# A change to a kernel

A Trainium2 kernel in raw Bass. Each change is traced through the code before it is run; then its result is given, and at the end why.

## The inputs

From the reference program:

~~~python
D_MODEL = 1024
BATCH = 1
SEQ = 512
DEPTH = 2
DEC_BATCH = 1
DEC_SEQ = 32
PAST_LEN = 512
CHUNK = 64
QBLK = 128
EPS = 1e-6
MLA_HEADS = 8
NOPE_DIM = 64
ROPE_DIM = 32
V_DIM = 64
Q_LORA = 384
KV_LORA = 256
ROPE_THETA = 10000.0
MLA_SCALE = (NOPE_DIM + ROPE_DIM) ** -0.5
DSA_HEADS = 8
DSA_KV_HEADS = 2
DSA_GROUP = DSA_HEADS // DSA_KV_HEADS
DSA_HEAD_DIM = 64
DSA_SCALE = DSA_HEAD_DIM ** -0.5
IDX_HEADS = 8
IDX_DIM = 64
IDX_W_SCALE = (IDX_HEADS ** -0.5) * (IDX_DIM ** -0.5)
TOPK_MAX = 256
NUM_BUCKETS = 32
MAX_DISTANCE = 128
W_A = MLA_HEADS * V_DIM
W_B = DSA_HEADS * DSA_HEAD_DIM
SPLIT_SIZES = (Q_LORA, KV_LORA, ROPE_DIM, W_A,
               W_B, DSA_KV_HEADS * DSA_HEAD_DIM, DSA_KV_HEADS * DSA_HEAD_DIM,
               IDX_HEADS * IDX_DIM, IDX_DIM, IDX_HEADS, W_B,
               D_MODEL, D_MODEL)
IN_WIDTH = sum(SPLIT_SIZES)
kernel_name = "hybrid_mla_dsa_streaming_step"
_drawn_inputs = setup_inputs
def setup_inputs(seed: int = 0) -> dict:
    key = jax.random.key(seed)
    ks = jax.random.split(key, 24)
    nrm = jax.random.normal
    f32 = jnp.float32
    H = MLA_HEADS
    return {
        "x_prompt": nrm(ks[0], (BATCH, SEQ, D_MODEL), f32),
        "x_sample": nrm(ks[1], (DEC_BATCH, DEC_SEQ, D_MODEL), f32),
        "c_prompt": nrm(ks[2], (BATCH, D_MODEL), f32),
        "c_sample": nrm(ks[3], (DEC_BATCH, D_MODEL), f32),
        "cache_ckv": nrm(ks[4], (DEPTH, DEC_BATCH, PAST_LEN, KV_LORA), f32),
        "cache_krope": nrm(ks[5], (DEPTH, DEC_BATCH, PAST_LEN, ROPE_DIM), f32),
        "cache_kb": nrm(ks[6], (DEPTH, DEC_BATCH, PAST_LEN, DSA_KV_HEADS, DSA_HEAD_DIM), f32),
        "cache_vb": nrm(ks[7], (DEPTH, DEC_BATCH, PAST_LEN, DSA_KV_HEADS, DSA_HEAD_DIM), f32),
        "cache_kidx": nrm(ks[8], (DEPTH, DEC_BATCH, PAST_LEN, IDX_DIM), f32),
        "w_ada": nrm(ks[9], (DEPTH, D_MODEL, 3 * D_MODEL), f32) * (0.5 * D_MODEL ** -0.5),
        "b_ada": nrm(ks[10], (DEPTH, 3 * D_MODEL), f32) * 0.01,
        "g_norm": 1.0 + 0.02 * nrm(ks[11], (DEPTH, D_MODEL), f32),
        "w_in": nrm(ks[12], (DEPTH, D_MODEL, IN_WIDTH), f32) * D_MODEL ** -0.5,
        "g_qnorm": 1.0 + 0.02 * nrm(ks[13], (DEPTH, Q_LORA), f32),
        "w_uq": nrm(ks[14], (DEPTH, Q_LORA, H * (NOPE_DIM + ROPE_DIM)), f32) * Q_LORA ** -0.5,
        "g_kvnorm": 1.0 + 0.02 * nrm(ks[15], (DEPTH, KV_LORA), f32),
        "w_ukv": nrm(ks[16], (DEPTH, KV_LORA, H * (NOPE_DIM + V_DIM)), f32) * KV_LORA ** -0.5,
        "w_oa": nrm(ks[17], (DEPTH, W_A, D_MODEL), f32) * W_A ** -0.5,
        "w_ob": nrm(ks[18], (DEPTH, W_B, D_MODEL), f32) * W_B ** -0.5,
        "w_out": nrm(ks[19], (DEPTH, D_MODEL, D_MODEL), f32) * D_MODEL ** -0.5,
        "rel_bias": nrm(ks[20], (NUM_BUCKETS, DSA_HEADS), f32) * 0.5,
        "g_final": 1.0 + 0.02 * nrm(ks[21], (D_MODEL,), f32),
    }
def setup_inputs(seed=0):
    import zlib
    import numpy as np
    out = dict(_drawn_inputs(seed))
    spreads = {}
    factors = {'cache_ckv': 5.827,
     'cache_krope': 8.0,
     'cache_kb': 3.404,
     'cache_vb': 2.799,
     'cache_kidx': 3.151,
     'b_ada': 4.138,
     'g_norm': 2.914,
     'g_qnorm': 8.0,
     'w_uq': 3.434,
     'g_kvnorm': 2.855,
     'rel_bias': 5.596,
     'g_final': 2.743}
    for name, (base, spread) in spreads.items():
        noise = np.random.default_rng([zlib.crc32(name.encode()), seed]).standard_normal(out[name].shape)
        drawn = base * np.exp(spread * noise) if base else spread * noise
        out[name] = __import__('jax').numpy.asarray(drawn.astype(out[name].dtype))
    for name, factor in factors.items():
        out[name] = (out[name] * factor).astype(out[name].dtype)
    return out
~~~

## The kernel

This version passes the check below. Parts that the changes do not touch are left out, as marked.

~~~python
from contextlib import ExitStack
import numpy as np
import concourse.bass as bass
from concourse import mybir
from concourse.alu_op_type import AluOpType as ALU
F32 = mybir.dt.float32
BF16 = mybir.dt.bfloat16
F32R = mybir.dt.float32r
ACT = mybir.ActivationFunctionType
AX = mybir.AxisListType
P = 128
D = 1024
TP, TS = 512, 32
NT = TP + TS
HF = NT // 2
PAST = 512
DEPTH = 2
KD = D // P
NH = 8
NOPE, ROPE, VD = 64, 32, 64
QL, KVL = 384, 256
# ... lines 22 to 25 left out
DSA_SCALE = float(HD ** -0.5)
IDX_SCALE = float((NH ** -0.5) * (HD ** -0.5))
TOPK_P, TOPK_S = TP // 4, (PAST + TS) // 4
CHUNK = 64
MASKED = 1e30
UNSEEN = -3.0e38
TAKEN = -3.4e38
CUT = -3.2e38
NQ = TP // P
DOFF, ND = 543, 672
EARLY_GB = 2
FIRST_DSA = 2 + NH * NQ
ADA_STEP = 6
RING = 3
SLOT = 1024
SPLIT = ("kx", "qi", "vb", "ga", "ckv", "cq", "gb", "qb", "kb", "ma", "mb", "wx")
# ... lines 42 to 52 left out
    for tile, before in zip(used[2:] + [("wx", 0), ("wx", 1)], used):
# ... lines 54 to 74 left out
def bank_jobs():
    j = [("kx", 0, b) for b in range(2)] + [("qi", t, b) for t in range(4) for b in range(2)]
    j += [("vb", 0, b) for b in range(2)]
# ... lines 78 to 90 stand in the diff
    s += [("dp", h, i) for h in range(NH) for i in range(NQ)]
    s += [("ds", g, 0) for g in range(2)]
    return s
# ... lines 94 to 98 left out
def half(b):
    return slice(b * HF, (b + 1) * HF)
def build(nc, A):
# ... lines 102 to 105 left out
    job_no = {j: i for i, j in enumerate(jobs)}
    steps = attention_steps()
    NS = len(steps)
    splits = [(k, n) for k, n, _, _ in tiles if k in SPLIT]
# ... lines 110 to 115 left out
    with ExitStack() as ctx:
        def sb(name, shape, dt=F32):
            return ctx.enter_context(nc.sbuf_tensor(name, shape, dt))
        def sem(name):
            return ctx.enter_context(nc.semaphore(name))
# ... lines 121 to 127 left out
        bias_s = sb("bias_s", [P, 2, NT])
        gate_a = sb("gate_a", [P, 4, NT])
        gate_b = sb("gate_b", [P, 4, NT])
        wide = sb("wide", [P, 4352 + 4096 + 2048])
        xT = wide[:, 0:4352].rearrange("p (k t) -> p k t", k=KD)
# ... lines 133 to 151 left out
        ckv = sb("ckv", [P, 2, NT])
        ck_s = sb("ck_s", [P, 2, NT])
        cv_s = sb("cv_s", [P, 5, KVL])
# ... lines 155 to 164 left out
        cq = probs
        pT = sb("pT", [P, 2, 5 * P])
        rstd = [pT[:, n, 0:NT] for n in range(2)]
        logit = sb("logit", [P, 2, NT])
        tmp = logit
        squares = sb("squares", [P, 3, NT])
        unread = squares.rearrange("p a t -> p (a t)")[:, 0:D]
        sel = {i: sb(f"sel{i}", [P, n], BF16) for i, n in ((1, 256), (2, 384), (3, 512), (4, NT))}
# ... lines 173 to 175 left out
        ones = sb("ones", [P, P])
        ident = sb("ident", [P, P])
        swap = sb("swap", [P, P])
# ... lines 179 to 184 left out
        silu_c = sb("silu_c", [P, 2, D])
# ... lines 186 to 190 left out
        mod = sb("mod", [P, 24, 2])
        amp = sb("amp", [P, KD, 2])
        eps = sb("eps", [P, 1])
# ... lines 194 to 198 left out
        ps = ctx.enter_context(nc.psum_tensor("ps", [P, 2, 512], F32))
# ... lines 200 to 202 left out
        def w(kind, n):
            return ring[:, slot_of[kind, n], :]
# ... lines 205 to 208 left out
        x_dram = nc.dram_tensor("x_between", [P, KD, NT], F32, kind="Internal").ap()
# ... lines 210 to 234 left out
        s_prod = sem("ada_products")
        s_sum = sem("ada_sums")
        s_sq = sem("first_squared")
        s_st = sem("first_summed")
        s_rt = sem("first_root")
        s_pre = sem("prelude_vector")
# ... lines 241 to 254 stand in the diff
                             ).then_inc(s_c, 16)
                for dst, src in ((relb[:, :], A["relb"]), (onehot, A["onehot"])):
                    sp.dma_start(dst, src).then_inc(s_bias_in, 16)
                for g in range(8):
# ... lines 259 to 261 left out
                    if g == 1:
                        for dst, src in ((ones[:, :], A["ones"]), (xT, A["xT"])):
                            sp.dma_start(dst, src).then_inc(s_x, 16)
# ... lines 265 to 267 left out
                for dst, src in ((b_ada[:, :], A["b_ada"][DEPTH - 1]), (g_x[:, :], A["g_x"][DEPTH - 1]),
                                 (masks_f, A["masks"]), (repeat_f, A["repeat"]),
                                 (ident[:, :], A["ident"]), (swap[:, :], A["swap"]), (rope_cos[:, :], A["cos"]), (rope_sin[:, :], A["sin"]),
                                 (g_fin[:, :], A["g_fin"])):
                    sp.dma_start(dst, src).then_inc(s_const, 16)
                sp.dma_start(x_dram, A["xT"]).then_inc(s_xout, 16)
                sp.wait_ge(s_bsb, 1)
# ... lines 275 to 280 stand in the diff
                    sp.dma_start(bias_s[TS * r:TS * r + TS, :, :], bass.AP(
                        tensor=scratch.tensor, offset=r * ND + DOFF - PAST - (TS - 1),
                        ap=[[1, TS], [4 * ND, 2], [1, NT]])).then_inc(s_btab, 16)
            @block.tensor
            def _(pe):
# ... lines 286 to 297 left out
            def _(act):
                act.wait_ge(s_c, 16)
                for g in range(2):
                    act.activation(th[:, g, :], silu_c[:, g, :], ACT.Tanh, scale=0.5).then_inc(s_tanh, 1)
# ... lines 302 to 316 stand in the diff
                        act.wait_ge(s_st, k - 2)
                    act.activation(squares[:, k % 3, :], xT[:, k, :], ACT.Square).then_inc(s_sq, 1)
                act.wait_ge(s_st, KD)
# ... lines 320 to 326 stand in the diff
            def _(pool):
# ... lines 328 to 338 stand in the diff
            def _(dve):
                chain = [0]
                def link(ins):
                    chain[0] += 1
                    ins.then_inc(s_pre, 1)
                    dve.wait_ge(s_pre, chain[0])
                link(dve.memset(eps[:, :], EPS))
                for g in range(2):
                    dve.wait_ge(s_tanh, g + 1)
                    dve.scalar_tensor_tensor(out=silu_c[:, g, :], in0=th[:, g, :], scalar=1.0, in1=silu_c[:, g, :],
                                             op0=ALU.add, op1=ALU.mult).then_inc(s_silu, 1)
# ... lines 350 to 371 left out
        s_wlo = sem("weights_lo_ready")
# ... lines 373 to 386 left out
        s_xsq = sem("x_squared")
        s_xsum = sem("x_squares_added")
        s_xst = sem("x_squares_summed")
        s_xrt = sem("x_root_taken")
        s_xin = sem("x_scaled")
        s_full = sem("bank_full")
        s_free = [sem(f"bank_free{b}") for b in range(3)]
# ... lines 394 to 401 left out
        s_sel = sem("selection_ready")
        s_gin = sem("gate_inputs_ready")
        s_gad = sem("gate_product")
        s_gat = sem("gates_ready")
# ... lines 406 to 409 left out
        s_lno = sem("latents_normed")
# ... lines 411 to 414 left out
        s_qrw = sem("rotary_queries_copied")
# ... lines 416 to 430 left out
        s_xup = sem("x_updated")
        s_vch = sem("vector_chain")
        s_ach = sem("scalar_chain")
        s_gch = sem("pool_chain")
        s_out = sem("outputs_stored")
# ... lines 436 to 458 left out
        first_of_use[NS - 2] = 2 + 2 * NH
        used_up = {}
        for n in range(24):
# ... lines 462 to 468 stand in the diff
            used_up[tile] = (s_wlo, i + 1)
# ... lines 470 to 475 stand in the diff
                def _(sp):
                    for dst, src in ((b_ada, A["b_ada"]), (g_x, A["g_x"]), (g_q, A["g_q"]), (g_kv, A["g_kv"])):
                        sp.dma_start(dst[:, :], src[layer]).then_inc(s_par, 16)
                    for n, (kind, t, p, width) in enumerate(tiles):
                        if (kind, t) == ("wx", 5):
                            sp.wait_ge(s_xout, 16)
                            for g in range(2):
                                sp.wait_ge(s_m, 8 * g + 8)
                                sp.dma_start(xT[:, 4 * g:4 * g + 4, :], x_dram[:, 4 * g:4 * g + 4, :]).then_inc(s_xld[g], 16)
# ... lines 485 to 508 left out
                def _(pe):
                    def loaded(kind, n):
                        pe.wait_ge(s_w[slot_of[kind, n]], 16 * load_no[kind, n])
                    def bank(job):
                        i = job_no[job]
                        if i >= 3:
                            pe.wait_ge(s_free[i % 3], i // 3)
                        return pj[i % 3]
# ... lines 517 to 521 left out
                    def project(job):
                        kind, t, b = job
                        pe.wait_ge(s_wlo, split_no[kind, t] + 1)
                        out = bank(job)
                        for k in range(KD):
                            last = three(out[:, 0:HF], (kind, t), k, b)
                        last.then_inc(s_full, 1)
# ... lines 529 to 594 left out
                    wt = w("uk", 0)[:, 0:1024].rearrange("p (c n) -> p c n", c=2)
                    for t in range(4):
# ... lines 597 to 600 left out
                        last.then_inc(s_full, 1)
                    loaded("uv", 0)
                    wt = w("uv", 0)[:, 0:1024].rearrange("p (c n) -> p c n", c=2)
                    for t in range(NQ):
                        out = bank(("uv", t, 0))
                        for c in range(2):
                            last = pe.matmul(out[:, :], ckv[:, c, P * t:P * t + P], wt[:, c, :],
# ... lines 608 to 635 stand in the diff
                    pe.wait_ge(s_qn, 8)
                    for h in range(NH):
                        if h % 4 == 0:
                            loaded("ukt", h // 4)
                        wt = ring[0:64, slot_of["ukt", h // 4], 0:1024].rearrange("p (h c) -> p h c", h=4)
# ... lines 641 to 708 left out
                    def values(s):
# ... lines 710 to 733 left out
                        if s == 1:
                            pe.wait_ge(s_oev, 1)
                            loaded("uvs", 0)
                            wt = w("uvs", 0)[:, 0:1024].rearrange("p (c n) -> p c n", c=2)
# ... lines 738 to 742 left out
                    for s in range(NS + 3):
                        if s < NS:
                            scores(s)
                        if 0 <= s - 2 < NS:
                            turn(s - 2)
                        if s - 3 >= 0:
# ... lines 749 to 754 stand in the diff
                        for b in range(2):
                            for a, (kind, src) in enumerate((("ya", gate_a), ("yb", gate_b))):
                                out = bank((kind, f, b))
                                for k in range(4):
                                    last = pe.matmul(out[:, 0:HF], w8("wo", f)[:, 4 * a + k, :], src[:, k, half(b)],
# ... lines 760 to 772 stand in the diff
                    def link(ins):
                        chain[0] += 1
                        ins.then_inc(s_ach, 1)
                        act.wait_ge(s_ach, chain[0])
                    def full(job):
                        i = job_no[job]
                        act.wait_ge(s_full, i + 1)
                        return pj[i % 3]
                    def free(ins, job):
                        ins.then_inc(s_free[job_no[job] % 3], 1)
# ... lines 783 to 795 left out
                    prepared = [0]
# ... lines 797 to 877 left out
                    act.activation(rstd[0].rearrange("p (b t) -> p b t", b=2), ps[:, :, 0:HF], ACT.Sqrt,
                                   bias=eps[:, :], scale=1.0 / KVL).then_inc(s_lrt, 1)
                    act.wait_ge(s_lst, 5)
                    for b in range(2):
                        last = act.activation(rstd[1][:, half(b)], pt[b][:, 0:HF], ACT.Sqrt,
                                              bias=eps[:, :], scale=1.0 / QL)
# ... lines 884 to 891 left out
                    act.wait_ge(s_out, 16)
                    for t in range(4):
                        src = full(("uk", t, 0))
                        act.activation(k_mla[0:64, 2 * t, :], src[0:64, :], ACT.Copy)
                        act.activation(k_mla[0:64, 2 * t + 1, :], src[64:128, :], ACT.Copy).then_inc(s_kv, 1)
                        act.wait_ge(s_kv, t + 1)
                        act.sem_inc(s_free[job_no["uk", t, 0] % 3], 1)
                    for t in range(NQ):
                        act.activation(v_mla[:, t, :], full(("uv", t, 0))[:, :], ACT.Copy).then_inc(s_kv, 1)
# ... lines 901 to 906 stand in the diff
                            act.activation(q_mla[0:64, 2 * t, half(b)], src[0:64, 0:HF], ACT.Copy)
# ... lines 908 to 919 stand in the diff
                    act.activation(qa_s[:, :, :].rearrange("p c n -> p (c n)"), po[:, :], ACT.Copy).then_inc(s_qac, 1)
                    def exp(s):
                        kind, h, i = steps[s]
# ... lines 923 to 925 left out
                        if kind[0] == "m":
# ... lines 927 to 931 left out
                            scale = 1.0
                        else:
                            src, scale = logit[:, s % 2, 0:n], -1.0
                        act.activation(dst, src, ACT.Exp, bias=negmax[:, s % 4:s % 4 + 1], scale=scale,
                                       accum_out=total[:, s % 4:s % 4 + 1]).then_inc(s_exp, 1)
# ... lines 937 to 953 left out
                    def project_out(job):
# ... lines 955 to 958 left out
                        if kind in ("qb", "kb"):
                            sparse_in[0] += 1
                            if kind == "qb":
                                end = HF if b == 0 else TP - HF
                                dst = reverse(qb[:, t, 0:TP], b * HF, b * HF + end)
                                ins = act.activation(dst, src[:, 0:end], ACT.Copy, scale=-DSA_SCALE)
                                if b:
                                    ins = act.activation(reverse(qb[:, t, TP:NT], 0, TS), src[:, end:HF], ACT.Copy,
                                                         scale=-DSA_SCALE)
# ... lines 968 to 971 left out
                        else:
                            merge_in[0] += 1
                            th = th_a if kind == "ma" else th_b
                            act.activation(th[:, t, half(b)], src, ACT.Tanh, scale=0.5).then_inc(s_mth, 1)
                            act.wait_ge(s_mth, merge_in[0])
                        act.sem_inc(s_free[job_no[job] % 3], 1)
                    for s in range(NS + 2):
# ... lines 979 to 982 left out
                        for job in fill_at.get(s - 1, ()):
                            filler(job)
                    for f in range(8):
# ... lines 986 to 1002 stand in the diff
                    def link(ins):
                        chain[0] += 1
                        ins.then_inc(s_vch, 1)
                        dve.wait_ge(s_vch, chain[0])
                    def full(job):
                        i = job_no[job]
                        dve.wait_ge(s_full, i + 1)
                        return pj[i % 3]
                    def free(ins, job):
                        ins.then_inc(s_free[job_no[job] % 3], 1)
# ... lines 1013 to 1047 left out
                    for n, (i, h) in enumerate(isteps):
# ... lines 1049 to 1052 left out
                        acc = widx[i][0:m, :]
                        weight = wi[0:m, i, h:h + 1]
                        if h == 0:
                            dve.tensor_scalar(acc, src, weight, None, ALU.mult).then_inc(s_iac, 1)
                        else:
                            dve.scalar_tensor_tensor(out=acc, in0=src, scalar=weight, in1=acc,
                                                     op0=ALU.mult, op1=ALU.add).then_inc(s_iac, 1)
# ... lines 1060 to 1074 stand in the diff
                        last = dve.scalar_tensor_tensor(out=ckv[:, c, :], in0=ckv[:, c, :], scalar=g_kv[:, c:c + 1],
                                                        in1=rstd[0], op0=ALU.mult, op1=ALU.mult)
                    last.then_inc(s_lno, 1)
                    link(dve.reciprocal(rstd[1], rstd[1]))
                    for c in range(3):
# ... lines 1080 to 1086 stand in the diff
                            job = ("uqs", r, b)
                            dve.wait_ge(s_qrw, 2 * r + b + 1)
                            dve.tensor_tensor(rope1[:, :], pT[:, r, half(b)], rope_cos[:, half(b)], ALU.mult)
                            link(dve.tensor_tensor(rope2[:, :], full(job)[:, 0:HF], rope_sin[:, half(b)], ALU.mult))
                            dve.sem_inc(s_free[job_no[job] % 3], 1)
                            for j in range(4):
                                rows = slice(32 * j, 32 * j + 32)
                                last = dve.tensor_tensor(q_mla[64:96, 4 * r + j, half(b)], rope1[rows, :], rope2[rows, :],
# ... lines 1095 to 1100 stand in the diff
                        n = P * (i + 1)
                        mx = negmax[:, s % 4:s % 4 + 1]
                        if kind == "ms":
                            ins = dve.tensor_reduce(mx, ps[:, :, 0:HF], AX.XY, ALU.max, negate=True)
                        elif kind == "mp":
                            ins = dve.tensor_reduce(mx, ps[:, s % 2, 0:n], AX.X, ALU.max, negate=True)
                        elif kind == "dp":
                            if h == 0 and i == 0:
                                dve.wait_ge(s_btab, 80)
                                dve.wait_ge(s_gat, 16)
# ... lines 1111 to 1159 left out
                    def adaptive(n, g):
                        if g == 0:
                            dve.wait_ge(s_w[slot_of["ada", n]], 16 * load_no["ada", n])
                        dve.tensor_tensor_reduce(unread, w("ada", n)[:, 0:D], silu_c[:, g, :],
                                                 1.0, 0.0, ALU.mult, ALU.add, mod[:, n, g:g + 1]).then_inc(s_ada, 1)
                        dve.wait_ge(s_ada, 2 * n + g + 1)
                    for s in range(NS + 4):
                        if s - 4 in ends:
                            outputs(s - 4)
                        if s - 4 == 1:
                            sample_outputs()
                        if s < NS:
# ... lines 1172 to 1177 stand in the diff
                    for g in range(2):
                        last = dve.scalar_tensor_tensor(out=mod[:, 16:24, g], in0=mod[:, 16:24, g], scalar=0.5,
                                                        in1=b_ada[:, 16:24], op0=ALU.mult, op1=ALU.add)
                    link(last)
                    link(dve.tensor_scalar(mod[:, 16:24, :], mod[:, 16:24, :], 0.5, None, ALU.mult))
                    dve.wait_ge(s_mth, 32)
                    for f in range(8):
                        for b in range(2):
# ... lines 1186 to 1190 left out
                            dve.sem_inc(s_free[job_no[jb] % 3], 1)
                            dve.wait_ge(s_free[job_no[ja] % 3], job_no[ja] // 3 + 1)
                            if f:
                                dve.wait_ge(s_mlo, 2 * f + b - 1)
# ... lines 1195 to 1226 stand in the diff
                    split = [0]
                    def rest(count=1):
                        for _ in range(count):
                            n = split[0]
                            split[0] += 1
                            pool.wait_ge(s_whi, n + 1)
# ... lines 1233 to 1240 stand in the diff
                    rest(2)
                    pool.wait_ge(s_wlo, 3)
                    pool.wait_ge(s_cache, 16 * 7)
# ... lines 1244 to 1246 left out
                    pool.tensor_copy(kr_s[64:96, TP:NT], kr[64:96, TP:NT]).then_inc(s_kxc, 1)
# ... lines 1248 to 1250 left out
                    def gate(gt, t, b):
# ... lines 1252 to 1254 left out
                        th, v = tmp[:, k % 2, 0:HF], tmp[:, k % 2, HF:NT]
                        pool.tensor_tensor(th, th, v, ALU.mult).then_inc(s_gad, 1)
                        pool.wait_ge(s_gad, k + 1)
                        pool.tensor_tensor(gt[:, t, half(b)], th, v, ALU.add).then_inc(s_gat, 1)
                    for t in range(4):
                        for b in range(2):
                            gate(gate_a, t, b)
                        rest()
                    rest(5)
                    for t in range(EARLY_GB):
# ... lines 1265 to 1278 stand in the diff
                            gate(gate_b, t, b)
                        rest()
                    rest(5)
                    pool.wait_ge(s_qkb, 10)
                    pool.tensor_copy(kb_s[:, TP:NT], kb[:, TP:NT]).then_inc(s_gch, 1)
                    pool.tensor_copy(qb_s[:, :].rearrange("p (a q) -> p a q", a=4), qb[:, :, TP:NT]).then_inc(s_gch, 1)
# ... lines 1285 to 1294 left out
        with nc.Block() as block:
            @block.vector
            def _(dve):
# ... lines 1298 to 1301 left out
            def _(sp):
# ... lines 1303 to 1312 left out
def _constants():
# ... lines 1314 to 1322 left out
    return {
# ... lines 1324 to 1326 left out
        "repeat": np.tile(np.eye(TS)[::-1], (1, 4)).astype(np.float32),
        "cos": np.tile(np.concatenate([cos, cos]), (4, 1)).astype(np.float32),
        "sin": np.tile(np.concatenate([-sin, sin]), (4, 1)).astype(np.float32),
# ... lines 1330 to 1334 left out
def _weights(l, w_ada, w_in, w_uq, w_ukv, w_oa, w_ob, w_out):
# ... lines 1336 to 1339 left out
    uk = ukv[:, :, 0:NOPE].reshape(KVL, NH * NOPE)
    uv = ukv[:, :, NOPE:].reshape(KVL, NH * VD)
    ob = w_ob[l].reshape(2, 4, 64, D).transpose(1, 0, 2, 3).reshape(4 * P, D)
    whole = {"uk": _tile(uk, slice(None)), "uv": _tile(uv, slice(None)), "uvs": _tile(uv, slice(None)),
             "vb": _tile(w_in[l], O_VB + r(P)),
             "kb": _tile(w_in[l], O_KB + r(P))}
    spans = {"qi": O_QI, "ga": O_GA, "ckv": O_CKV, "cq": O_CQ, "ma": O_MA, "mb": O_MB}
    parts = []
    for kind, t, p, width in stored_tiles():
        if kind == "ada":
            a = w_ada[(l + 1) % DEPTH if t < 16 else l][:, span(0, t)].T
        elif kind in whole:
            a = whole[kind]
        elif kind == "kx":
            a = np.concatenate([_tile(w_in[(l + 1) % DEPTH], np.concatenate([O_KI + r(64), O_KR + r(32), O_WI + r(NH)])),
                                np.zeros((P, KD, 24), np.float32)], axis=2)
        elif kind in spans:
            a = _tile(w_in[l], span(spans[kind], t))
# ... lines 1358 to 1365 stand in the diff
        elif kind == "ukt":
            a = ukv[:, 4 * t:4 * t + 4, 0:NOPE].transpose(2, 1, 0)
        elif kind == "wo":
            a = np.concatenate([_tile(w_oa[l], span(0, t)), _tile(ob, span(0, t))], axis=1)
# ... lines 1370 to 1374 left out
def kernel(x_prompt, x_sample, c_prompt, c_sample, cache_ckv, cache_krope, cache_kb, cache_vb, cache_kidx,
# ... lines 1376 to 1380 left out
        np.asarray(a) for a in (x_prompt, x_sample, c_prompt, c_sample, cache_ckv, cache_krope, cache_kb, cache_vb,
                                cache_kidx, w_ada, b_ada, g_norm, w_in, g_qnorm, w_uq, g_kvnorm, w_ukv, w_oa, w_ob,
                                w_out, rel_bias, g_final))
# ... lines 1384 to 1388 left out
    ins.update(
        xT=x.T.reshape(KD, P, NT).transpose(1, 0, 2), c=c, relb=rel_bias,
# ... lines 1391 to 1394 left out
        ckv=cache_ckv[:, 0].reshape(DEPTH, 4, P, KVL).transpose(0, 2, 1, 3),
# ... lines 1396 to 1423 left out
    return tuple(np.ascontiguousarray(a) for a in out)
~~~

## The check

Each version is built for the chip and then run in the instruction-level simulator with its race detector on. The run must end, and the outputs must be finite and agree with the reference within bounds. A version can fail by a data race, a semaphore race, a deadlock, NaN or inf, wrong values, a read of memory that it has not written, or a refusal by the build. The simulator fills memory that was never written with NaN and refuses most reads of bytes that still belong to an earlier tile.

## Change 1, to the kernel above

~~~diff
--- before.py
+++ after.py
@@ -78,13 +78,17 @@
     for k, n in (("ga", 4), ("ckv", 2), ("cq", 3), ("gb", EARLY_GB)):
         j += [(k, t, b) for t in range(n) for b in range(2)]
     j += [("uk", t, 0) for t in range(4)] + [("uv", t, 0) for t in range(4)]
-    j += [("uqn", t, b) for t in range(4) for b in range(2)]
-    j += [(k, r, b) for k in ("uqr", "uqs") for r in range(2) for b in range(2)]
+    j += [("uqr", r, b) for r in range(2) for b in range(2)]
+    j += [("uqn", t, b) for t in range(2) for b in range(2)]
+    j += [("uqs", r, b) for r in range(2) for b in range(2)]
+    j += [("uqn", t, b) for t in range(2, 4) for b in range(2)]
     j += fillers()
     for f in range(8):
         j += [(k, f, b) for b in range(2) for k in ("ya", "yb")]
-    j += [("wx", f, b) for f in range(8) for b in range(2)]
+    j += [("wx", f, b) for f, b in last_order()]
     return j
+def last_order():
+    return [(f, b) for f in range(6) for b in range(2)] + [(6, 0), (7, 0), (6, 1), (7, 1)]
 def attention_steps():
     s = [("ms", m, 0) for m in range(2)]
     s += [("mp", h, i) for h in range(NH) for i in range(NQ)]
@@ -241,14 +245,14 @@
         ada_pair = [wide[:, o:o + 2 * D].rearrange("p (a k) -> p a k", a=2) for o in (4352, 4352 + 2 * D, 4352 + 4 * D)]
         ada_pair += [buf.rearrange("p a t -> p (a t)")[:, o:o + 2 * D].rearrange("p (a k) -> p a k", a=2)
                      for buf, o in ((gate_a, 0), (qb, 0), (ring, 0), (bias_p, 0), (bias_p, 2 * D))]
-        pool_tiles = (2, 5, 8, 11)
+        pool_tiles = (2, 4, 7, 9, 12)
         summed = ck_s.rearrange("p a t -> p (a t)")[:, 0:D]
-        prod = gate_b.rearrange("p a t -> p (a t)")[:, 0:2 * D].rearrange("p (a k) -> p a k", a=2)
+        th = gate_b.rearrange("p a t -> p (a t)")[:, 0:2 * D].rearrange("p (a k) -> p a k", a=2)
+        prod = [th[:, 0, :], th[:, 1, :]] + [buf.rearrange("p a t -> p (a t)")[:, 0:D] for buf in (bias_s, ckv)]
         with nc.Block() as block:
             onehot = probs[0:NBK, 0:2, :].rearrange("p a t -> p (a t)")[:, 0:ND]
             masks_f = pT[:, 1, 0:3 * P].rearrange("p (a c) -> p a c", a=3)
             repeat_f = pT[0:TS, 1, 3 * P:4 * P]
-            th = prod
             @block.sync
             def _(sp):
                 sp.dma_start(silu_c[:, :, :], bass.AP(tensor=A["c"].tensor, offset=0, ap=[[0, P], [D, 2], [1, D]])
@@ -275,6 +279,7 @@
                 sp.dma_start(scratch, tmp[0:NH, :, :].rearrange("p a t -> p (a t)")[:, 0:ND]).then_inc(s_bout, 16)
                 sp.wait_ge(s_bout, 16)
                 sp.wait_ge(s_sums_done, 1)
+                sp.wait_ge(s_sum, 2 * len(pool_tiles))
                 sp.dma_start(bias_p[:, :, :], bass.AP(
                     tensor=scratch.tensor, offset=DOFF - 384 - (P - 1), ap=[[1, P], [ND, NH], [1, TP]])).then_inc(s_btab, 16)
                 for r in range(4):
@@ -302,15 +307,18 @@
                 act.wait_ge(s_brow, 1)
                 act.activation(tmp[0:NH, :, :].rearrange("p a t -> p (a t)")[:, 0:ND].rearrange("p (b n) -> p b n", b=2),
                                turned[0:NH, :, 0:ND // 2], ACT.Copy).then_inc(s_bsb, 1)
-                def tile_sums(n):
-                    act.wait_ge(s_prod, n + 1)
-                    for g in range(2):
-                        act.activation(cv_s.rearrange("p a t -> p (a t)")[:, 0:D], prod[:, g, :], ACT.Copy,
-                                       accum_out=mod[:, pool_tiles[n], g:g + 1]).then_inc(s_sum, 1)
-                        act.wait_ge(s_sum, 2 * n + g + 1)
+                def sums(count):
+                    for _ in range(count):
+                        n = summed_up[0]
+                        summed_up[0] += 1
+                        act.wait_ge(s_prod, n + 1)
+                        act.activation(cv_s.rearrange("p a t -> p (a t)")[:, 0:D], prod[n % 4], ACT.Copy,
+                                       accum_out=mod[:, pool_tiles[n // 2], n % 2:n % 2 + 1]).then_inc(s_sum, 1)
+                        act.wait_ge(s_sum, n + 1)
+                summed_up = [0]
                 for k in range(KD):
-                    if k % 3 == 0:
-                        tile_sums(k // 3)
+                    if k in (0, 3, 6):
+                        sums(2)
                     if k == 0:
                         act.wait_ge(s_x, 32)
                     if k >= 3:
@@ -320,7 +328,7 @@
                 act.wait_ge(s_pre, 1)
                 act.activation(rstd[0].rearrange("p (b t) -> p b t", b=2), ps[:, :, 0:HF], ACT.Sqrt,
                                bias=eps[:, :], scale=1.0 / D).then_inc(s_rt, 1)
-                tile_sums(3)
+                sums(2 * len(pool_tiles) - summed_up[0])
                 act.wait_ge(s_kx0, 16)
                 act.activation(w_hi[:, 0, :], ring[:, 2, :], ACT.Copy).then_inc(s_kx0h, 1)
             @block.gpsimd
@@ -328,11 +336,11 @@
                 pool.wait_ge(s_silu, 2)
                 for n, t in enumerate(pool_tiles):
                     pool.wait_ge(s_first[t // 2], 16)
-                    if n:
-                        pool.wait_ge(s_sum, 2 * n)
                     for g in range(2):
-                        last = pool.tensor_tensor(prod[:, g, :], ada_pair[t // 2][:, t % 2, :], silu_c[:, g, :], ALU.mult)
-                    last.then_inc(s_prod, 1)
+                        if 2 * n + g >= 4:
+                            pool.wait_ge(s_sum, 2 * n + g - 3)
+                        pool.tensor_tensor(prod[(2 * n + g) % 4], ada_pair[t // 2][:, t % 2, :], silu_c[:, g, :],
+                                           ALU.mult).then_inc(s_prod, 1)
                 pool.wait_ge(s_kx0h, 1)
                 pool.tensor_tensor(w_lo[:, 0, :], ring[:, 2, :], w_hi[:, 0, :].bitcast(F32), ALU.subtract)
             @block.vector
@@ -462,7 +470,7 @@
             used_up["ada", n] = (s_ada, 2 * n + 2)
         for j, i in job_no.items():
             k, t, _ = j
-            k, t = {"uk": ("uk", 0), "uv": ("uv", 0), "uqn": ("uq", t // 2), "uqr": ("uq", 2), "ya": ("wo", t), "yb": ("wo", t)}.get(k, (k, t))
+            k, t = {"uk": ("uk", 0), "uv": ("uv", 0), "uqn": ("uq", 1 + t // 2), "uqr": ("uq", 0), "ya": ("wo", t), "yb": ("wo", t)}.get(k, (k, t))
             if (k, t) not in used_up or used_up[k, t][1] < i + 1:
                 used_up[k, t] = (s_full, i + 1)
         for tile, i in split_no.items():
@@ -470,6 +478,7 @@
         used_up["ukt", 0] = (s_qap, 1)
         used_up["ukt", 1] = (s_qap, 2)
         used_up["uvs", 0] = (s_oat, 1)
+        added = {job: n + 1 for n, job in enumerate(j for j in last_order() if j[0])}
         with nc.Fori(0, DEPTH) as layer:
             with nc.Block() as block:
                 @block.sync
@@ -608,28 +617,29 @@
                                              start=(c == 0), stop=(c == 1))
                         last.then_inc(s_full, 1)
                     pe.wait_ge(s_lno, 2)
+                    wt = w("uq", 0)[:, 0:768].rearrange("p (a c n) -> p a c n", a=2, c=3)
+                    loaded("uq", 0)
+                    for r in range(2):
+                        for b in range(2):
+                            out = bank(("uqr", r, b))
+                            for c in range(3):
+                                last = pe.matmul(out[:, 0:HF], wt[:, r, c, :], cq[:, c, half(b)], start=(c == 0), stop=(c == 2))
+                            last.then_inc(s_full, 1)
                     for t in range(4):
-                        loaded("uq", t // 2)
-                        wt = w("uq", t // 2)[:, 0:768].rearrange("p (a c n) -> p a c n", a=2, c=3)
+                        if t == 2:
+                            for r in range(2):
+                                for b in range(2):
+                                    pe.wait_ge(s_qrw, 2 * r + b + 1)
+                                    pe.matmul(bank(("uqs", r, b))[:, 0:HF], swap[:, :], pT[:, r, half(b)],
+                                              start=True, stop=True).then_inc(s_full, 1)
+                        loaded("uq", 1 + t // 2)
+                        wt = w("uq", 1 + t // 2)[:, 0:768].rearrange("p (a c n) -> p a c n", a=2, c=3)
                         for b in range(2):
                             out = bank(("uqn", t, b))
                             for c in range(3):
                                 last = pe.matmul(out[:, 0:HF], wt[:, t % 2, c, :], cq[:, c, half(b)],
                                                  start=(c == 0), stop=(c == 2))
                             last.then_inc(s_full, 1)
-                    loaded("uq", 2)
-                    wt = w("uq", 2)[:, 0:768].rearrange("p (a c n) -> p a c n", a=2, c=3)
-                    for r in range(2):
-                        for b in range(2):
-                            out = bank(("uqr", r, b))
-                            for c in range(3):
-                                last = pe.matmul(out[:, 0:HF], wt[:, r, c, :], cq[:, c, half(b)], start=(c == 0), stop=(c == 2))
-                            last.then_inc(s_full, 1)
-                    for r in range(2):
-                        for b in range(2):
-                            pe.wait_ge(s_qrw, 2 * r + b + 1)
-                            pe.matmul(bank(("uqs", r, b))[:, 0:HF], swap[:, :], pT[:, r, half(b)],
-                                      start=True, stop=True).then_inc(s_full, 1)
                     for c in range(2):
                         last = pe.transpose(pt[0][0:TS, P * c:P * c + P], ckv[:, c, TP:NT], ident[:, :])
                     last.then_inc(s_ctr, 1)
@@ -749,6 +759,9 @@
                             values(s - 3)
                         for job in fill_at.get(s, ()):
                             project(job)
+                    def new_squares(b):
+                        pe.wait_ge(s_xsum, 13 + b)
+                        pe.matmul(ps[:, b, 0:HF], ones[:, :], squares[:, 2, half(b)], start=True, stop=True).then_inc(s_xst, 1)
                     pe.wait_ge(s_oev, 3 + 2 * NH)
                     for f in range(8):
                         loaded("wo", f)
@@ -760,13 +773,11 @@
                                                      start=(k == 0), stop=(k == 3))
                                 last.then_inc(s_full, 1)
                     pe.wait_ge(s_mlo, 16)
-                    for f in range(8):
-                        for b in range(2):
-                            project(("wx", f, b))
-                    pe.wait_ge(s_xsum, 7)
-                    for b in range(2):
-                        last = pe.matmul(ps[:, b, 0:HF], ones[:, :], squares[:, 2, half(b)], start=True, stop=True)
-                    last.then_inc(s_xst, 1)
+                    for f, b in last_order():
+                        if (f, b) == (7, 1):
+                            new_squares(0)
+                        project(("wx", f, b))
+                    new_squares(1)
                 @block.scalar
                 def _(act):
                     chain = [0]
@@ -901,6 +912,12 @@
                         act.wait_ge(s_kv, 4 + t + 1)
                         act.sem_inc(s_free[job_no["uv", t, 0] % 3], 1)
                     act.wait_ge(s_lno, 2)
+                    for r in range(2):
+                        for b in range(2):
+                            job = ("uqr", r, b)
+                            act.activation(pT[:, r, half(b)], full(job)[:, 0:HF], ACT.Copy).then_inc(s_qrw, 1)
+                            act.wait_ge(s_qrw, 2 * r + b + 1)
+                            act.sem_inc(s_free[job_no[job] % 3], 1)
                     for t in range(4):
                         for b in range(2):
                             src = full(("uqn", t, b))
@@ -908,12 +925,6 @@
                             act.activation(q_mla[0:64, 2 * t + 1, half(b)], src[64:128, 0:HF], ACT.Copy).then_inc(s_qn, 1)
                             act.wait_ge(s_qn, 2 * t + b + 1)
                             act.sem_inc(s_free[job_no["uqn", t, b] % 3], 1)
-                    for r in range(2):
-                        for b in range(2):
-                            job = ("uqr", r, b)
-                            act.activation(pT[:, r, half(b)], full(job)[:, 0:HF], ACT.Copy).then_inc(s_qrw, 1)
-                            act.wait_ge(s_qrw, 2 * r + b + 1)
-                            act.sem_inc(s_free[job_no[job] % 3], 1)
                     act.wait_ge(s_ctr, 1)
                     act.activation(cv_s[0:TS, 4, :], pt[0][0:TS, 0:KVL], ACT.Copy).then_inc(s_ctc, 1)
                     act.wait_ge(s_qap, 2)
@@ -986,17 +997,20 @@
                         for b in range(2):
                             act.wait_ge(s_m, 2 * f + b + 1)
                             act.activation(h_hi[:, f, half(b)], probs[:, 2, half(b)], ACT.Copy).then_inc(s_mhi, 1)
-                    for k in range(KD):
-                        if prepared[0] < len(splits):
+                    for n, (f, b) in enumerate(last_order()):
+                        if b == 0 and prepared[0] < len(splits):
                             prepare()
-                        act.wait_ge(s_xup, k + 1)
-                        act.dma_start(x_dram[:, k, :], xT[:, k, :]).then_inc(s_out, 16)
-                        if k >= 3:
-                            act.wait_ge(s_xsum, k - 2)
-                        act.activation(squares[:, k % 2 if k else 2, :], xT[:, k, :], ACT.Square).then_inc(s_xsq, 1)
-                    act.wait_ge(s_xst, 1)
-                    act.activation(rstd[0].rearrange("p (b t) -> p b t", b=2), ps[:, :, 0:HF], ACT.Sqrt,
-                                   bias=eps[:, :], scale=1.0 / D).then_inc(s_xrt, 1)
+                        act.wait_ge(s_xup, n + 1)
+                        if f >= 3:
+                            act.wait_ge(s_xsum, added[f - 2, b])
+                        act.activation(squares[:, f % 2 if f else 2, half(b)], xT[:, f, half(b)],
+                                       ACT.Square).then_inc(s_xsq, 1)
+                        if b:
+                            act.dma_start(x_dram[:, f, :], xT[:, f, :]).then_inc(s_out, 16)
+                        if (f, b) in ((6, 1), (7, 1)):
+                            act.wait_ge(s_xst, f - 5)
+                            act.activation(rstd[0][:, half(f - 6)], ps[:, f - 6, 0:HF], ACT.Sqrt,
+                                           bias=eps[:, :], scale=1.0 / D).then_inc(s_xrt, 1)
                 @block.vector
                 def _(dve):
                     chain = [0]
@@ -1060,15 +1074,16 @@
                         dve.wait_ge(s_iac, n + 1)
                         if h == NH - 1 and i < 4:
                             link(dve.memset(acc[0:CHUNK, width - CHUNK:width], UNSEEN))
-                    def select(i):
+                    def select(i, rounds, end=True):
                         m = P if i < 4 else TS
                         acc = widx[i][0:m, :]
-                        for _ in range((TOPK_P if i < 4 else TOPK_S) // 8):
+                        for _ in range(rounds):
                             link(dve.max(top8[0:m, :], acc))
                             link(dve.match_replace(acc, top8[0:m, :], acc, TAKEN))
-                        dve.tensor_scalar(sel[i][0:m, :], acc, CUT, MASKED, ALU.is_gt, ALU.mult).then_inc(s_sel, 1)
+                        if end:
+                            dve.tensor_scalar(sel[i][0:m, :], acc, CUT, MASKED, ALU.is_gt, ALU.mult).then_inc(s_sel, 1)
                     for i in (1, 2, 3):
-                        select(i)
+                        select(i, TOPK_P // 8)
                     dve.wait_ge(s_lrt, 2)
                     link(dve.reciprocal(rstd[0], rstd[0]))
                     for c in range(2):
@@ -1080,7 +1095,7 @@
                         last = dve.scalar_tensor_tensor(out=cq[:, c, :], in0=cq[:, c, :], scalar=g_q[:, c:c + 1],
                                                         in1=rstd[1], op0=ALU.mult, op1=ALU.mult)
                     last.then_inc(s_lno, 1)
-                    select(4)
+                    select(4, TOPK_S // 8 - 7, end=False)
                     dve.wait_ge(s_out, 16)
                     for r in range(2):
                         for b in range(2):
@@ -1095,6 +1110,7 @@
                                                          ALU.add)
                             last.then_inc(s_qr, 1)
                             dve.wait_ge(s_qr, 2 * r + b + 1)
+                    select(4, 3, end=False)
                     def row_max(s):
                         kind, h, i = steps[s]
                         dve.wait_ge(s_sco, s + 1)
@@ -1172,6 +1188,8 @@
                             row_max(s)
                         if 0 <= s - 1 < NS:
                             norm(s - 1)
+                        if ADA_STEP - 4 <= s < ADA_STEP:
+                            select(4, 1, end=(s == ADA_STEP - 1))
                         if 0 <= s - ADA_STEP < 48:
                             adaptive(*divmod(s - ADA_STEP, 2))
                     modulation(dve, link)
@@ -1195,32 +1213,38 @@
                             dve.tensor_tensor(probs[:, 2, half(b)], probs[:, 0, 0:HF], probs[:, 1, 0:HF],
                                               ALU.add).then_inc(s_m, 1)
                             dve.wait_ge(s_m, 2 * f + b + 1)
-                    def add_squares(k):
-                        dve.wait_ge(s_xsq, k + 1)
-                        dve.tensor_tensor(squares[:, 2, :], squares[:, 2, :], squares[:, k % 2, :],
-                                          ALU.add).then_inc(s_xsum, 1)
-                        dve.wait_ge(s_xsum, k)
-                    for f in range(8):
+                    def add_squares(n):
+                        f, b = last_order()[n]
+                        if f:
+                            dve.wait_ge(s_xsq, n + 1)
+                            acc = squares[:, 2, half(b)]
+                            dve.tensor_tensor(acc, acc, squares[:, f % 2, half(b)], ALU.add).then_inc(s_xsum, 1)
+                            dve.wait_ge(s_xsum, added[f, b])
+                    for n, (f, b) in enumerate(last_order()):
                         dve.wait_ge(s_xld[f // 4], 16)
-                        for b in range(2):
-                            job = ("wx", f, b)
-                            src = full(job)
-                            end = HF if b == 0 else TP - HF
-                            x = xT[:, f, b * HF:b * HF + end]
-                            last = dve.scalar_tensor_tensor(out=x, in0=src[:, 0:end], scalar=mod[:, 16 + f, 0:1], in1=x,
-                                                            op0=ALU.mult, op1=ALU.add)
-                            if b:
-                                x = xT[:, f, TP:NT]
-                                last = dve.scalar_tensor_tensor(out=x, in0=src[:, end:HF], scalar=mod[:, 16 + f, 1:2],
-                                                                in1=x, op0=ALU.mult, op1=ALU.add)
-                            link(last)
-                            dve.sem_inc(s_free[job_no[job] % 3], 1)
-                        dve.sem_inc(s_xup, 1)
-                        if f >= 2:
-                            add_squares(f - 1)
-                    add_squares(7)
-                    dve.wait_ge(s_xrt, 1)
-                    dve.reciprocal(rstd[0], rstd[0]).then_inc(s_vch, 1)
+                        job = ("wx", f, b)
+                        src = full(job)
+                        end = HF if b == 0 else TP - HF
+                        x = xT[:, f, b * HF:b * HF + end]
+                        last = dve.scalar_tensor_tensor(out=x, in0=src[:, 0:end], scalar=mod[:, 16 + f, 0:1], in1=x,
+                                                        op0=ALU.mult, op1=ALU.add)
+                        if b:
+                            x = xT[:, f, TP:NT]
+                            last = dve.scalar_tensor_tensor(out=x, in0=src[:, end:HF], scalar=mod[:, 16 + f, 1:2],
+                                                            in1=x, op0=ALU.mult, op1=ALU.add)
+                        last.then_inc(s_xup, 1)
+                        dve.wait_ge(s_xup, n + 1)
+                        dve.sem_inc(s_free[job_no[job] % 3], 1)
+                        if 0 < n < 13:
+                            add_squares(n - 1)
+                        elif n == 13:
+                            add_squares(12)
+                            add_squares(13)
+                    add_squares(14)
+                    add_squares(15)
+                    for b in range(2):
+                        dve.wait_ge(s_xrt, b + 1)
+                        link(dve.reciprocal(rstd[0][:, half(b)], rstd[0][:, half(b)]))
                     dve.drain()
                 @block.gpsimd
                 def _(pool):
@@ -1233,8 +1257,9 @@
                             slot = (n + 1) % 2
                             pool.tensor_tensor(w_lo[:, slot, :], w(*splits[n]), w_hi[:, slot, :].bitcast(F32),
                                                ALU.subtract).then_inc(s_wlo, 1)
-                    rest()
                     for k in range(1, KD, 2):
+                        if k == 5:
+                            rest()
                         pool.wait_ge(s_hhi, k + 1)
                         last = pool.tensor_tensor(h_lo[:, k, :], squares[:, k // 2 % 2, :], h_hi[:, k, :].bitcast(F32),
                                                   ALU.subtract).then_inc(s_hp, 1)
@@ -1265,14 +1290,12 @@
                         for b in range(2):
                             gate(gate_b, t, b)
                         rest()
+                    pool.wait_ge(s_lno, 1)
+                    pool.tensor_copy(ck_s[:, :, TP:NT], ckv[:, :, TP:NT]).then_inc(s_gch, 1)
                     pool.wait_ge(s_qr, 4)
-                    pool.wait_ge(s_gat, 8 + 2 * EARLY_GB)
-                    pool.wait_ge(s_wlo, split[0])
+                    pool.wait_ge(s_gch, 1)
                     pool.tensor_copy(qr_s[64:96, :].rearrange("p (h q) -> p h q", h=NH),
                                      q_mla[64:96, :, TP:NT]).then_inc(s_gch, 1)
-                    pool.wait_ge(s_lno, 1)
-                    pool.wait_ge(s_gch, 1)
-                    pool.tensor_copy(ck_s[:, :, TP:NT], ckv[:, :, TP:NT]).then_inc(s_gch, 1)
                     pool.wait_ge(s_gch, 2)
                     for t in range(EARLY_GB, 4):
                         for b in range(2):
@@ -1358,8 +1381,8 @@
         elif kind in ("gb", "qb"):
             a = _tile(w_in[l], pair(O_GB if kind == "gb" else O_QB, t))
         elif kind == "uq":
-            if t < 2:
-                cols = [np.concatenate([96 * h + r(64) for h in (2 * q, 2 * q + 1)]) for q in (2 * t, 2 * t + 1)]
+            if t:
+                cols = [np.concatenate([96 * h + r(64) for h in (2 * q, 2 * q + 1)]) for q in (2 * t - 2, 2 * t - 1)]
             else:
                 cols = [np.concatenate([96 * h + 64 + r(32) for h in range(4 * g, 4 * g + 4)]) for g in range(2)]
             a = np.stack([_tile(w_uq[l], c) for c in cols], axis=1)
~~~

### Trace

1. The diff, hunk by hunk.
 - `bank_jobs`: order becomes uqr, uqn 0-1, uqs, uqn 2-3; the wx jobs follow `last_order()`.
 - Prologue: `pool_tiles` has five tiles; `prod` becomes four buffers (two of `gate_b`, `bias_s`, `ckv`); `th` is named on `gate_b`.
 - Prologue sync: added wait on `s_sum` at 10. Act: `sums` per product. Pool: one `s_prod` increment per product.
 - `used_up`: uq tiles renumbered; `added` is new.
 - PE: uqr first, uqs between uqn 1 and 2; `new_squares(b)` on `s_xsum`, `ps[:, b]`, `s_xst`.
 - Act: uqr copies before uqn; tail per half, with `s_xup`, `s_xsum`, `s_xsq`, `s_xst`, `s_xrt`.
 - DVE: `select(4)` split; tail per half.
 - Pool: `rest()` moved to k == 5; ck_s and qr_s copies swapped, two waits removed.
 - `_weights`: uq columns renumbered.

2. Prologue products. Each of 10 products raises `s_prod` by 1 and each sum raises `s_sum` by 1. First trips: products 0 to 3 go to four distinct buffers with no wait. Product 4 reuses `prod[0]` and waits for `s_sum` at 4+0-3 = 1, the sum of product 0. Last: product 9 reuses `prod[1]` and waits for 6, the sum of product 5. Act waits for `s_prod` at n+1. It calls `sums(2)` three times (6), then `sums(10 - 6)`. Each sum increments once, so 10 is reached and the sync wait is met. `bias_s` is rewritten by DMA only after that wait on the same sequencer. Could `bias_p` be overwritten while Pool reads tile 12 (pair 6)? Its sum precedes `s_sum` 10, so no. Sizes: `bias_s` and `ckv` flatten to 2*544 = 1088 ≥ 1024 floats. `th` is read by DVE before `s_silu` 2, for which Pool waits. All these are SBUF operands, so GpSimd may use them. Closed for the printed lines; the DVE's own tile list is left out.

3. uq reorder. Tile 0 now holds rotary columns (`if t:` sends tiles 1 and 2 to pairs 2t-2 and 2t-1: 0,1 and 2,3). PE uses `1 + t // 2` for uqn, and `used_up` agrees: uqn maps to `1 + t // 2`, uqr to 0. PE issue order equals job order: four uqr, uqn t=0,1, four uqs, uqn t=2,3. Could the uqr copy into `pT[:, r, ...]` hit `rstd`, which aliases it? Act waits for `s_lno` 2 first, after the last reads of both `rstd` by DVE. Could banks cycle? uqs is freed by DVE, which in its uqs loop needs from other engines only uqr copies and PE's swap matmuls; uqn 2-3 wait for those frees. Act frees uqn 0-1 without DVE. No cycle.

4. `select(4)` rounds. TOPK_S = 544//4 = 136, 136//8 = 17. The pieces are 17-7 = 10, then 3, then one at each of s = 2, 3, 4, 5: 17 in all. `end` is true only at s = 5, so `s_sel` gets the same number of increments. Sparse steps begin at FIRST_DSA = 34, later. What `widx[4]` aliases is left out.

5. Pool reorder. ck_s is copied after `s_lno` 1, then `s_gch` 1, then qr_s after `s_qr` 4, then `s_gch` 2. The final count is unchanged. The removed waits on `s_gat` and `s_wlo` may have guarded an alias of `qr_s`; its declaration is left out, so no claim is made. `rest()` at k == 5 runs once, as k takes 1, 3, 5, 7.

6. The tail order. `last_order()` indices: 0 to 11 are f = 0..5, both halves; 12 = (6,0), 13 = (7,0), 14 = (6,1), 15 = (7,1). `added` drops f = 0, so (1,0) is 1, (5,1) is 10, (6,0) is 11, (7,0) is 12, (6,1) is 13, (7,1) is 14.

7. DVE increments of `s_xsum`. `if 0 < n < 13: add_squares(n - 1)` covers indices 0 to 11; `if f:` skips 0 and 1, leaving 10 increments by n = 12. At n == 13, `add_squares(12)` and `add_squares(13)` bring it to 12. At n = 14 and n = 15 neither branch runs. `add_squares(14)` and `add_squares(15)` stand after the loop and bring 13 and 14.

8. PE waits. At `(f, b) == (7, 1)` PE runs `new_squares(0)`, which is `pe.wait_ge(s_xsum, 13 + b)` with b = 0: 13. Only then does it run `project(("wx", 7, 1))`. Could 13 be reached without that projection? The thirteenth increment is `add_squares(14)`, after the DVE loop. The loop's n = 15 trip runs `full(("wx", 7, 1))`, a wait for `s_full` raised by that very projection. So PE waits for `s_xsum` 13, DVE waits for PE's last wx bank, and neither moves. The half-0 sum needs only index 13, count 12, so the threshold is one too high.

9. Could a hidden increment supply the missing one? The earlier code added k = 1 to 7, each followed by `dve.wait_ge(s_xsum, k)`, and PE waited for 7. An additional increment would have let that wait pass before the last add, so the count is 7 from zero. The new `dve.wait_ge(s_xsum, added[f, b])` uses the same origin. No printed line elsewhere raises it.

10. Act joins the stall. At n = 14, (6,1), it writes its squares, then `act.wait_ge(s_xst, f - 5)` is 1, and that 1 comes only from `new_squares(0)`. Act's squares at (6,1) do raise `s_xsq` to 15, but DVE does not consume that until after its loop. Other Act waits close: for f = 7, b = 0 it wants `added[5, 0]` = 9, which is reached by DVE's n = 11 trip. The `ps[:, b]` halves are separate banks, so no earlier stop arises there.

11. Weighing. The prologue, uq order, select and Pool counts close on the printed lines, apart from aliases left out. The tail stall happens at the end of the first layer on every schedule: PE at `s_xsum` 13, DVE at `s_full` for (7,1), Act at `s_xst` 1. The forecast is a deadlock.

Verdict before the run: it deadlocks (chance of passing: 3 in 100).

### Result

The version deadlocked.

~~~text
DeadlockException: Deadlock detected!
simulate(): machine quiescent with 12 timeline(s) still parked — deadlock:
  Core 0: DVE waits for PE, PE waits for DVE.
  The program has branches, so an instruction said to be still to come may never run.
  Core 0: DVE is stuck at I-7175 (TensorScalarPtr, kernel.py:1229): bank_full (Sem155) is 151 and must be >= 152. PE I-965 (Matmult, kernel.py:530) adds 1 on each pass of its loop, and PE is stuck in that loop at I-4615; 151 more instructions would add to it.
  Core 0: PE is stuck at I-4615 (Matmult, kernel.py:764): x_squares_added (Sem151) is 12 and must be >= 13. DVE I-7078 (TensorTensor, kernel.py:1221) adds 1 on each pass of its loop, and DVE is stuck in that loop at I-7175; 13 more instructions would add to it.
  Core 0: PL is stuck at I-7424 (EventSemaphore, just after kernel.py:1258): barrier_Pool_Activation_PE_DVE_SP_gather (Sem96) is 0 and must be >= 4. ACT I-7415 (Drain, just after kernel.py:1012) would add 1, but comes 6 instructions after I-5819, where ACT is stuck; 11 more instructions would add to it.
  Core 0: ACT is stuck at I-5819 (Activation, kernel.py:1012): x_squares_summed
~~~

## Trying a fix

Step 8 found it. PE's `Sem151` is 12 and must be 13; DVE's `Sem155` is 151 and must be 152, the (7, 1) projection. ACT's own line is cut at `x_squares_summed`. The threshold must be `added[7, b]`: 12 for half 0, 14 for half 1.

~~~diff
--- before.py
+++ after.py
@@ -761,5 +761,5 @@
                             project(job)
                     def new_squares(b):
-                        pe.wait_ge(s_xsum, 13 + b)
+                        pe.wait_ge(s_xsum, added[7, b])
                         pe.matmul(ps[:, b, 0:HF], ones[:, :], squares[:, 2, half(b)], start=True, stop=True).then_inc(s_xst, 1)
                     pe.wait_ge(s_oev, 3 + 2 * NH)
~~~

DVE reaches 12 at n == 13, before it needs the (7, 1) bank, so `new_squares(0)` can run and the last projection follows. The later adds, 13 and 14, touch only half 1, so the half-0 matmul reads finished sums; 14 still covers half 1. The remaining risk is a fault hidden by the stall: the removed Pool waits or left-out users of `s_xup`. That is a moderate doubt; a pass is likely. Chance of passing: 88 in 100.

The patched version passed the check.

The run confirms that thresholds 12 and 14 let the last projection and both halves' sums finish; the patched version was not run on a chip. The patch cures the fault and adds no more order than needed: the half-0 sum still goes ahead of the (7, 1) projection, and nothing of the change is given up. The hunks on other parts passed along with it, which proves none of them alone.

## Why change 1 failed

The rule is plain in the code: a wait must not need an increment that depends on an instruction behind it on its own queue. Before the change, PE's one wait on `s_xsum` stood after all sixteen wx projections, so nothing that DVE's loop needed was behind it. A chip would hang too (not run): the Trainium skill's page on debugging hangs lists unsatisfiable semaphore waits as a cause.

The trace in hindsight. The forecast was right. Step 8 decided it, resting on the counts of steps 6 and 7, which hold. Step 9's count from zero was inferred from the earlier wait for 7; the message confirms it. Steps 2, 4 and 5 left open the DVE's own tile list and the aliases of `widx[4]` and `qr_s`, which stand on left-out lines. The patched version passed with only this wait changed, so the check found no fault there.

To carry over. When a change reorders the work that raises a semaphore, or moves a wait on it, recount each wait's threshold in the new order, and check that the increment reaching it does not need an instruction placed behind that wait on the same queue.
